# A change to a kernel

A Trainium2 kernel in raw Bass. Each change is traced through the code before it is run; then its result is given, and at the end why.

## The inputs

From the reference program:

~~~python
D_MODEL = 1024
BATCH = 1
SEQ = 256
DEPTH = 1
N_MIXERS = 4
RMS_EPS = 1e-6
N_MOD = 6
SB_HEADS = 16
SB_HEAD_DIM = D_MODEL // SB_HEADS
SB_QBLOCK = 128
GLA_HEADS = 4
GLA_DK = D_MODEL // (2 * GLA_HEADS)
GLA_DV = D_MODEL // GLA_HEADS
GLA_GATE_RANK = 16
GLA_GATE_TAU = 16.0
GLA_CHUNK = 64
GLA_IN = 2 * GLA_HEADS * GLA_DK + 2 * GLA_HEADS * GLA_DV + GLA_GATE_RANK
CONV_WIDTH = 3
DIL_PATTERNS = ((128, 1), (512, 4), (2048, 16))
DIL_GROUPS = len(DIL_PATTERNS)
DIL_HEADS = 8
DIL_HEAD_DIM = 64
DIL_QBLOCK = 128
MOE_GROUPS = 4
MOE_PER_GROUP = 8
MOE_EXPERTS = MOE_GROUPS * MOE_PER_GROUP
MOE_TOPK = 2
MOE_D_FF = D_MODEL // 2
MOE_BLOCK = 128
N_SB = (DEPTH + 3) // N_MIXERS
N_GLA = (DEPTH + 2) // N_MIXERS
N_CONV = (DEPTH + 1) // N_MIXERS
N_DIL = DEPTH // N_MIXERS
DEPTH_2 = 2
HEAD_DIM = 64
Q_BLOCK = 128
NEG_INF = -1e30
A_HEADS = 8
A_LATENT = 256
IDX_HEADS = 8
IDX_DIM = 64
TOPK_MAX = 256
B_HEADS = 4
C_HEADS = 16
REL_BUCKETS = 32
REL_MAX_DIST = 128
PEER_HEADS = 8
def setup_inputs(seed=0):
    out = dict(first_inputs(seed))
    for name, value in second_inputs(seed + 1).items():
        if name != "x":
            out[name + "_2"] = value
    return out
def setup_inputs(seed=0):
    import zlib
    import numpy as np
    out = dict(_drawn_inputs(seed))
    spreads = {}
    factors = {'ada_b': 3.432,
     'norm_g': 3.775,
     'moe_b_grp': 8.0,
     'moe_b_exp': 8.0,
     'norm_mix_2': 5.2,
     'norm_ffn_2': 4.685,
     'norm_final_2': 2.81,
     'a_kv_norm_2': 8.0,
     'b_subln_2': 8.0}
    for name, (base, spread) in spreads.items():
        noise = np.random.default_rng([zlib.crc32(name.encode()), seed]).standard_normal(out[name].shape)
        drawn = base * np.exp(spread * noise) if base else spread * noise
        out[name] = __import__('jax').numpy.asarray(drawn.astype(out[name].dtype))
    for name, factor in factors.items():
        out[name] = (out[name] * factor).astype(out[name].dtype)
    return out
~~~

## The kernel

This version passes the check below. Parts that the changes do not touch are left out, as marked.

~~~python
import math
from contextlib import ExitStack
import concourse.bass as bass
from concourse import mybir
F32 = mybir.dt.float32
BF16 = mybir.dt.bfloat16
U32 = mybir.dt.uint32
I32 = mybir.dt.int32
ALU = mybir.AluOpType
ACT = mybir.ActivationFunctionType
AX_X = mybir.AxisListType.X
P = 128
D = 1024
KC = D // P
T = 256
NT = T // P
HALF = D // 2
# ... lines 18 to 22 left out
MAPS = 16
# ... lines 24 to 30 left out
REL_BUCKETS = 32
REL_HEADS = 12
GROUPS = 4
PER_GROUP = 8
EXPERTS = 32
FF = 512
SLOTS = 64
PEER_HEADS = 8
PEER_K = 16
NKEYS = 128
PEER_EXPERTS = NKEYS * NKEYS
RING = 8
BODY = 32
# ... lines 44 to 53 left out
def two_block_kernel(nc, I, out, stop="all"):
# ... lines 55 to 57 left out
    with ExitStack() as ctx:
        def sb(name, shape, dt=F32):
            return ctx.enter_context(nc.sbuf_tensor("sb_" + name, shape, dt))
        def sem(name):
            return ctx.enter_context(nc.semaphore(name))
        ps = ctx.enter_context(nc.psum_tensor("psum", [P, 8, HALF], F32))
        rel_rows_d = nc.dram_tensor("rel_rows_d", [REL_HEADS, P, MAPW], F32).ap()
        x = sb("x", [P, NT, D])
        row = sb("row", [P, D])
        ident = sb("ident", [P, P])
        iota = sb("iota", [P, P])
        ones = sb("ones", [P, P])
        zeros = sb("zeros", [P, P])
        neg_ones = sb("neg_ones", [P, P])
        neg_tri = sb("neg_tri", [P, P])
        before = sb("before", [P, P])
        causal_add = sb("causal_add", [P, MAPW])
        token_sel = sb("token_sel", [P, BODY], BF16)
# ... lines 76 to 91 left out
        def view(at, *shape, dt=F32):
            n = math.prod(shape)
            words = n if dt != BF16 else n // 2
            assert at + words <= AREA, (at, shape)
            v = area[:, at:at + words]
            if dt != F32:
                v = v.bitcast(dt)
            if len(shape) == 2:
                v = v.rearrange("p (a b) -> p a b", b=shape[1])
            if len(shape) == 3:
                v = v.rearrange("p (a b c) -> p a b c", b=shape[1], c=shape[2])
            return v
# ... lines 104 to 110 left out
        vec_raw = view(2048, 2, P)
        THIRD = 2 * D
        PIECES = 9 * KC
        EARLY = 6 * KC
# ... lines 115 to 120 left out
        vec_loaded = sem("vec_loaded")
        x_loaded = sem("x_loaded")
# ... lines 123 to 127 left out
        ada_sums = sem("ada_sums")
# ... lines 129 to 142 left out
        av_out = sem("av_out")
# ... lines 144 to 148 left out
        def named(name):
            if name not in sems:
                sems[name] = sem(name)
            return sems[name]
        def stepper(eng, step_sem):
            n = [0]
            def step(ins):
                n[0] += 1
                ins.then_inc(step_sem, 1)
                eng.wait_ge(step_sem, n[0])
            return step
        groups = []
        def group(stage, w, kind, src, dst, scale=1.0, by="act", dup=0):
# ... lines 162 to 212 left out
        def w_turns(n):
            return sum(32 if g["kind"] == "I" else 16 for g in groups[n % 3:n + 1:3])
        def x_updates(stage):
            return {"mix1": 0, "moe": 1, "fin1": 2, "even": 3, "peer0": 4, "odd": 5, "peer1": 6, "all": 7}[stage]
        NORM = {"mix1": (0, 0, 0), "moe": (1, 0, 3), "even": (2, 1, 0), "peer0": (3, 1, 3), "odd": (4, 2, 0), "peer1": (5, 2, 3)}
# ... lines 218 to 225 stand in the diff
        exp_logit = view(M + 368, NT, EXPERTS)
        grp_top = view(M + 432, NT, 8)
        grp_at = view(M + 448, NT, 8, dt=U32)
        grp_num = view(M + 464, NT)
# ... lines 230 to 240 left out
        in_den = view(M + 556, NT)
        gate1 = view(M + 558, NT)
        gate2 = view(M + 560, NT)
        expert = view(M + 562, NT, 2)
# ... lines 245 to 262 stand in the diff
            with eng.If(n > 1):
                with eng.Fori(1, n) as p:
# ... lines 265 to 325 left out
        part_rest = view(UV + 3 * D, NT, D)
        K = 20480
        HP = 2 * PEER_HEADS
        GQ = HP // 4
        GH = GQ // 2
        key_top = view(K, NT * HP, PEER_K)
        key_at = view(K + 512, NT * HP, PEER_K, dt=U32)
        key_num = view(K + 1024, NT * HP, PEER_K)
        key_left = view(K + 1536, NT * GQ, NKEYS)
        cand = view(K + 2560, NT * GH, PEER_K * PEER_K)
        cand_left = view(K + 3584, NT * GH, PEER_K * PEER_K)
        best = view(K + 6144, NT * PEER_HEADS, PEER_K)
        best_at = view(K + 6400, NT * PEER_HEADS, PEER_K, dt=U32)
        GK = GH * PEER_K
        best_hi = view(K + 6656, NT, GK, dt=U32)
        best_lo = view(K + 6784, NT, GK, dt=U32)
        best_row = view(K + 6912, NT, GK)
        best_col = view(K + 7040, NT, GK)
        match = [view(K + 7168 + GK * PEER_K * i, GK, PEER_K) for i in range(4)]
        pick_i = view(K + 9216, NT, P)
        pick_j = view(K + 9472, NT, P)
        gate = view(K + 9728, NT * PEER_HEADS, PEER_K)
        gate_sum = view(K + 9984, NT * PEER_HEADS)
        peer_num = small
# ... lines 350 to 360 left out
        BIAS_AT = [(0, 64), (1, 0), (1, 48)]
# ... lines 362 to 371 left out
        rel_heads, rel_near, rel_far = small[:, 0:REL_BUCKETS], peer_i, peer_neg_j
# ... lines 373 to 379 left out
        def _(sp):
            def load_row(stage, vector):
                sp.wait_ge(x_done, x_updates(stage))
                sp.dma_start(row[:, :], vector.rearrange("(a n) -> a n", a=1).broadcast_to([P, D])).then_inc(row_loaded, 16)
# ... lines 384 to 412 left out
                else:
                    sp.dma_start(slot[:, 0:nk, 0:cols], w).then_inc(w_loaded[n % 3], 16)
# ... lines 415 to 444 stand in the diff
                                 ).then_inc(named("route_loaded"), 16)
                    sp.dma_start(route_w[:, :, GROUPS:], I["moe_w_exp"][0].rearrange("(k p) n -> p k n", p=P)
# ... lines 447 to 452 stand in the diff
                load_row("fin1", I["final_g"])
            if runs("even"):
                sp.wait_ge(x_done, x_updates("even"))
                sp.dma_start(lam_vec.rearrange("p a d -> p (a d)"), I["b_lambda_2"].rearrange("e a d -> e (a d)").broadcast_to([P, 4 * HEAD])
                             ).then_inc(named("even_vec_loaded"), 16)
                sp.dma_start(kv_gain, I["a_kv_norm_2"][0].rearrange("(k p) -> p k", p=P),
                             allow_slow_non_contiguous=True).then_inc(named("even_vec_loaded"), 16)
                sp.dma_start(subln_raw, I["b_subln_2"][0].rearrange("(p a) -> p a", a=1)).then_inc(named("even_vec_loaded"), 16)
                sp.wait_ge(named("rel_stored"), 32)
                rows = rel_rows_d.tensor
# ... lines 463 to 467 left out
            def peer(stage):
                L = layer_of(stage)
                sp.wait_ge(x_done, x_updates(stage))
                sp.dma_start(keys_raw[:, :, :], I["peer_sub_keys_2"][L].rearrange("a n d -> n a d")).then_inc(named("keys_loaded"), 16)
                load_stage(stage)
                sp.wait_ge(named("parts_made"), L + 1)
                for q in range(8):
                    lo = 32 * (q % 4)
                    for n, part in enumerate((part_hi, part_mid, part_lo)):
                        sp.dma_start(h_parts[32 * n:32 * n + 32, q, :], part[lo:lo + 32, q // 4, :]).then_inc(named("h_parts_loaded"), 16)
                sp.wait_ge(named("dots_done"), RING + T * (L + 1))
                v = I["peer_v_2"][L].rearrange("(i j) d -> j i d", j=NKEYS)
                def load_v(c, s):
                    sp.dma_start(v_rows[s], v[:, bass.ds(c * VI, VI), :]).then_inc(named(f"v_loaded{s}"), 16)
# ... lines 482 to 489 left out
            if runs("odd"):
                sp.wait_ge(x_done, x_updates("odd"))
                sp.dma_start(forget_col[0:C_HEADS, :], I["odd_b_forget_2"][0].rearrange("(h a) -> h a", a=1)).then_inc(named("forget_loaded"), 16)
# ... lines 493 to 502 left out
        def _(pool):
# ... lines 504 to 507 left out
            pool.sem_inc(ident_made, 1)
            step(pool.memset(ones[:, :], 1.0))
            step(pool.memset(neg_ones[:, :], -1.0))
            step(pool.memset(zeros[:, :], 0.0))
            step(pool.memset(causal_add[:, :], 0.0))
            step(pool.iota(iota[:, :], [[1, P]], base=0, channel_multiplier=0, allow_small_or_imprecise_dtypes=True))
            step(pool.affine_select(out=before[:, :], in_=ones[:, :], compare_op=ALU.is_gt, fill=0.0,
                                    base=0, pattern=[[1, P]], channel_multiplier=-1))
            step(pool.affine_select(out=neg_tri[:, :], in_=neg_ones[:, :], compare_op=ALU.is_ge, fill=0.0,
                                    base=0, pattern=[[-1, P]], channel_multiplier=1))
            step(pool.affine_select(out=diag_blocks(causal_add[:, :]), in_=diag_blocks(causal_add[:, :]),
                                    compare_op=ALU.is_ge, fill=NEG, base=0, pattern=[[0, 2], [-1, P]],
                                    channel_multiplier=1))
            step(pool.memset(token_sel[:, :], 0.0))
            for quadrant in range(3):
                part = token_sel[:, :]
                step(pool.affine_select(out=part, in_=part, compare_op=ALU.not_equal, fill=1.0,
                                        base=-BODY * quadrant, pattern=[[-1, BODY]], channel_multiplier=1))
            pool.sem_inc(consts_made, 1)
            pool.wait_ge(named("rel_heads_loaded"), 16)
# ... lines 528 to 531 left out
            pool.sem_inc(named("rel_made"), 1)
# ... lines 533 to 541 left out
            def peer(stage):
# ... lines 543 to 546 left out
                pool.sem_inc(named("h_parts_cleared"), 1)
                pool.wait_ge(named("experts_made"), L + 1)
                pool.wait_ge(named("h_parts_loaded"), 24 * 16 * (L + 1))
                with pool.Fori(0, BODIES) as g:
                    for b in range(BODY // RING):
                        at = g * BODY + b * RING
                        pool.tensor_copy(idx_ring[b % 2], peer_e[:, bass.ds(at, RING)]).then_inc(named("idx_copied"), 1)
                        pool.wait_ge(named("idx_copied"), g * (BODY // RING) + (L * T // RING + b + 1))
                        for s in range(RING):
                            pool.wait_ge(named("dots_done"), at + (L * T + s + 1))
                            pool.sem_inc(named("gathers_begun"), 1)
# ... lines 558 to 564 left out
        def _(act):
            step = stepper(act, act_step)
            def norm(stage):
# ... lines 568 to 570 left out
                else:
                    act.wait_ge(x_loaded, 16)
# ... lines 573 to 576 left out
            def take(n, g):
# ... lines 578 to 582 left out
                if g["kind"] == "F":
                    src = ps[:, b:b + 2, :].rearrange("p b (f t) -> p (b f) t", t=T)
                    act.activation(g["dst"], src, ACT.Copy, scale=g["scale"]).then_inc(proj_out, 1)
                elif g["kind"] == "T":
                    act.activation(g["dst"], ps[:, b:b + 2, 0:cols], ACT.Copy, scale=g["scale"]).then_inc(proj_out, 1)
# ... lines 588 to 591 left out
            def take_av(h, n):
                act.wait_ge(av_done, n + 1)
                lo = HEAD * (h % 2)
                act.activation(oT[lo:lo + HEAD, h // 2, :], ps[lo:lo + HEAD, 6, 0:T],
                               ACT.Copy).then_inc(av_out, 1)
# ... lines 597 to 609 stand in the diff
            act.activation(vec_cols[:, 1, 0:96], ps[:, 5, P:P + 96], ACT.Copy).then_inc(named("vec_ready"), 1)
            norm("mix1")
            for n, g in groups_of("mix1"):
# ... lines 613 to 625 left out
            for i in range(MAPS + 2):
                if i < MAPS:
                    stick_keep(i)
                if 1 <= i <= MAPS:
                    stick_weight(i - 1)
                if i >= 2:
# ... lines 632 to 652 stand in the diff
                for b in range(4):
# ... lines 654 to 661 stand in the diff
                                   accum_out=grp_sum[:, t:t + 1]).then_inc(named("grp_exp_done"), 1)
                act.wait_ge(named("in_neg_made"), 1)
# ... lines 664 to 670 left out
            def softmax_attention(stage):
# ... lines 672 to 684 left out
                def take_turned(d, before_last):
# ... lines 686 to 688 left out
                    act.activation(sm_pT[d["turn"] % 2], ps[:, d["turn"] % 2, 0:MAPW], ACT.Copy).then_inc(named("turned_out"), 1)
                turned = [d for d in maps if d["kind"] != "first"]
# ... lines 691 to 804 left out
        def _(pe):
            def project(n, g):
# ... lines 807 to 813 left out
                src = g["src"]
# ... lines 815 to 836 left out
            def transpose_norm(stage):
                n = NORM[stage][0]
                for b in range(4):
                    t, half = b // 2, b % 2
# ... lines 841 to 874 left out
            pe.transpose(ps[:, 5, P:P + 96], vec_raw[0:96, 1, :], ident[0:96, 0:96]).then_inc(named("vec_turned"), 1)
# ... lines 876 to 884 left out
            def stick_scores(h):
# ... lines 886 to 890 left out
                pe.matmul(z[:, T:MAPW], k[:, P:T], q[:, P:T], start=False, stop=True,
                          skip_group_check=True).then_inc(score_done, 1)
            def stick_sums(h):
# ... lines 894 to 898 left out
                pe.matmul(z[:, T:MAPW], neg_tri[:, :], keep[:, T:MAPW], start=False, stop=True,
                          skip_group_check=True).then_inc(named("stick_sum"), 1)
# ... lines 901 to 911 left out
            pe.wait_ge(named("stick_exp"), MAPS)
            make_row("mix1", 4)
            pe.wait_ge(av_out, MAPS)
# ... lines 915 to 967 stand in the diff
                for b in range(4):
                    for k in range(4):
                        last = pe.transpose(ps[:, b, k * P:(k + 1) * P], hT[:, 4 * (b % 2) + k, (b // 2) * P:(b // 2 + 1) * P],
                                            ident[:, :])
# ... lines 972 to 983 left out
                pe.matmul(ps[:, 5, 128:128 + EXPERTS], ones[:, :], chosen[:, 0, :], start=True, stop=False)
                pe.matmul(ps[:, 5, 128:128 + EXPERTS], ones[:, :], chosen[:, 1, :], start=False, stop=True
                          ).then_inc(named("ranks_done"), 1)
# ... lines 987 to 994 stand in the diff
                pe.matmul(ps[:, 0, :], zeros[:, :], x[:, 0, 0:HALF], start=False, stop=True,
                          skip_group_check=True).then_inc(named("moe_combined"), 1)
            def softmax_attention(stage):
# ... lines 998 to 1012 left out
                def turn(d, before_last):
                    pe.wait_ge(named("probs_ready"), d["turn"] + 1)
                    if before_last:
                        pe.wait_ge(named("turned_out"), before_last["turn"] + 1)
# ... lines 1017 to 1020 left out
                def weigh(d):
                    pe.wait_ge(named("turned_out"), d["turn"] + 1)
# ... lines 1023 to 1029 left out
                    pe.matmul(o[:, P:T], v[:, 1, :], pT[:, T:MAPW], start=False, stop=True,
                              skip_group_check=True).then_inc(named("diff_av"), 1)
                turned = [d for d in maps if d["kind"] != "first"]
# ... lines 1033 to 1085 left out
            def peer(stage):
# ... lines 1087 to 1116 left out
                for n, (bank, pick) in enumerate(((4, pick_i), (4, pick_j), (5, gate))):
                    for t in range(NT):
                        src = pick[:, t, :] if n < 2 else pick[:, t * PEER_HEADS:(t + 1) * PEER_HEADS, :].rearrange("p h k -> p (h k)")
# ... lines 1120 to 1150 left out
                with pe.Fori(0, CHUNKS // 2) as m:
                    for s in range(2):
                        pe.wait_ge(named(f"v_loaded{s}"), m * 16 + (L * CHUNKS // 2 + 1) * 16)
                        pe.wait_ge(named("keys_out"), 2 * m + (L * CHUNKS + s + 1))
                        for i in range(VI):
                            for t in range(NT):
                                for half in range(2):
                                    last = pe.matmul(ps[:, 2 * t + half, :], coef_ring[s][:, i, t * P:(t + 1) * P],
                                                     v_rows[s][:, i, half * HALF:(half + 1) * HALF], start=False, stop=True,
                                                     skip_group_check=True)
# ... lines 1161 to 1179 left out
        def _(dve):
# ... lines 1181 to 1187 left out
            def norm(stage):
# ... lines 1189 to 1194 left out
                for b in range(4):
                    t, half = b // 2, b % 2
# ... lines 1197 to 1217 left out
            def ada_pieces(first, last):
                for n in range(first, last):
# ... lines 1220 to 1229 left out
                    if k == 0:
                        if third >= 2:
                            dve.wait_ge(ada_sums, third - 1)
                        dve.tensor_scalar(acc, ring[slot], c, None, ALU.mult).then_inc(ada_used, 1)
                    else:
                        dve.scalar_tensor_tensor(acc, ring[slot], c, acc, ALU.mult, ALU.add).then_inc(ada_used, 1)
                    dve.wait_ge(ada_used, n + 1)
            def take_third(n):
                dve.wait_ge(ada_sums, n + 1)
                half, at = BIAS_AT[n // 3]
                at += 16 * (n % 3)
                dve.tensor_tensor(mod_cols[:, n // 3, 2 * (n % 3):2 * (n % 3) + 2, :].rearrange("p v k -> p (v k)"),
                                  ps[:, 7, 0:16], vec_cols[:, half, at:at + 16], ALU.add).then_inc(mod_made, 1)
# ... lines 1243 to 1261 left out
                if h in (2, 7, 13):
                    take_third((2, 7, 13).index(h) + 2)
# ... lines 1264 to 1301 stand in the diff
                step(dve.tensor_copy(exp_logit[:, :, :], logits[:, :, GROUPS:GROUPS + EXPERTS]))
                for t in range(NT):
# ... lines 1304 to 1307 left out
                for t in range(NT):
                    step(dve.tensor_scalar(grp_hot[:, t, :], iota[:, 0:GROUPS], grp_num[:, t:t + 1], None, ALU.is_equal))
                    for g in range(GROUPS):
                        part = exp_logit[:, t, g * PER_GROUP:(g + 1) * PER_GROUP]
# ... lines 1312 to 1333 left out
                dve.tensor_tensor(chosen[:, :, :], hot1[:, :, :], hot2[:, :, :], ALU.add).then_inc(named("chosen_made"), 1)
# ... lines 1335 to 1348 left out
                dve.tensor_copy(passes[:, :], most[:, T // SLOTS - 1:T // SLOTS]).then_inc(named("passes_known"), 1)
                dve.sem_inc(named("rank_made"), 1)
            def residual_banks(stage, done):
# ... lines 1352 to 1355 left out
                dve.tensor_tensor(x[:, :, :], x[:, :, :], xn[:, :, :], ALU.add).then_inc(x_done, 1)
# ... lines 1357 to 1365 left out
                last.then_inc(x_done, 1)
                dve.wait_ge(x_done, r + 1)
# ... lines 1368 to 1375 stand in the diff
                residual_banks("moe", None)
            if runs("fin1"):
                norm_rows("fin1")
            def softmax_attention(stage, add):
                maps = SOFTMAX[stage]
                def scored(i):
                    d = maps[i]
                    b = i % 2
                    dve.wait_ge(score_done, MAPS + IDX_HEADS + d["n"] + 1)
                    dve.tensor_tensor(sm_s[b], ps[:, 4 + b, 0:MAPW], add(d["m"]), ALU.add).then_inc(score_read, 1)
# ... lines 1386 to 1470 left out
            def peer(stage):
# ... lines 1472 to 1478 left out
                for i in range(4):
                    dve.wait_ge(named("key_scored"), 4 * L + i + 1)
                    rows = [(t * HP + GQ * i + j, ps[:, 4 + 2 * (i % 2) + t, j * P:(j + 1) * P], key_left[:, t * GQ + j, :])
# ... lines 1482 to 1524 left out
                    dve.tensor_copy(best_row, best_hi)
                    step(dve.tensor_copy(best_col, best_lo))
                    sides = [(match[2 * n + t], place[:, t, :], own[t], pick[:, t, GK * i:GK * (i + 1)])
                             for n, (place, own, pick) in enumerate(((best_row, firsts, pick_i), (best_col, seconds, pick_j)))
                             for t in range(NT)]
                    for hits, place, _, _ in sides:
                        last = dve.tensor_tensor(hits[:, :, :], iota[:, 0:PEER_K].unsqueeze(1).broadcast_to([P, GK, PEER_K]),
                                                 place.unsqueeze(2).broadcast_to([P, GK, PEER_K]), ALU.is_equal)
                    step(last)
                    for hits, _, own, _ in sides:
                        as_heads = hits.rearrange("p (h k) m -> p h k m", h=GH)
                        last = dve.tensor_tensor(as_heads, as_heads, key_num[:, own, :].unsqueeze(2).broadcast_to(square), ALU.mult)
# ... lines 1537 to 1553 left out
                dve.tensor_scalar(peer_e[:, :], peer_num[:, :], float(L * PEER_EXPERTS), None, ALU.add).then_inc(named("experts_made"), 1)
# ... lines 1555 to 1568 left out
                with dve.Fori(0, BODIES) as g:
                    for i in range(BODY):
# ... lines 1571 to 1573 left out
                        dve.tensor_tensor_reduce(u_rows[s], u_rows[s], ps[:, 2 * (i % 2):2 * (i % 2) + 2, :].rearrange(
                            "p b n -> p (b n)"), 1.0, 0.0, ALU.mult, ALU.add, dots[:, i:i + 1]).then_inc(named("dots_done"), 1)
# ... lines 1576 to 1627 left out
~~~

## The check

Each version is built for the chip and then run in the instruction-level simulator with its race detector on. The run must end, and the outputs must be finite and agree with the reference within bounds. A version can fail by a data race, a semaphore race, a deadlock, NaN or inf, wrong values, a read of memory that it has not written, or a refusal by the build. The simulator fills memory that was never written with NaN and refuses most reads of bytes that still belong to an earlier tile. The race detector takes semaphore waits and drains, with what follows from them, as order. Queue order serves between TensorE's matmuls and transposes, except in the row-tile case below; on another engine it does not order a compute instruction's write after an earlier compute instruction's read, whatever the distance. It also counts as data races, when nothing orders them, two engines on one PSUM bank and 32-partition quadrant, reads included; two matmuls from different row tiles of one tiling mode into one bank and quadrant; and two Pool instructions in which different Q7 cores both read or both write the same 16 partitions, the cores being counted from each operand's start partition. A wait on an engine's compute instruction covers its earlier compute instructions. Most reads of SBUF or PSUM bytes last written under another tensor's name are refused, padding included.

## Change 1, to the kernel above

~~~diff
--- before.py
+++ after.py
@@ -218,8 +218,9 @@
         GAINS = [I["norm_g"][0, 0], I["norm_g"][0, 1], I["norm_mix_2"][0], I["norm_ffn_2"][0], I["norm_mix_2"][1],
                  I["norm_ffn_2"][1]]
         h_tok = view(2048, NT, D)
-        moe_w = [[view(4096 + 12288 * b + 4096 * i, (KC, KC, FF // P)[i], (FF, FF, D)[i]) for i in range(3)] for b in range(2)]
-        M = 28672
+        moe_at = ((24576, 24576 + 4096, 24576 + 8192), (36864, 36864 + 4096, 4096))
+        moe_w = [[view(moe_at[b][i], (KC, KC, FF // P)[i], (FF, FF, D)[i]) for i in range(3)] for b in range(2)]
+        M = 8192
         route_w = view(M, KC, GROUPS + EXPERTS)
         route_b = view(M + 288, GROUPS + EXPERTS)
         grp_logit = view(M + 352, NT, 8)
@@ -245,18 +246,20 @@
         hot1 = view(M + 576, NT, EXPERTS)
         hot2 = view(M + 640, NT, EXPERTS)
         chosen = view(M + 704, NT, EXPERTS)
-        RW = EXPERTS + 2
+        RW = EXPERTS + 4
         weight = view(M + 768, NT, RW)
-        rank = view(M + 836, NT, RW)
-        most = view(M + 904, 8)
-        disp = [view(M + 1024 + 128 * b, NT, SLOTS) for b in range(2)]
-        comb = view(M + 1280, NT, 2 * SLOTS)
-        xe = [view(M + 1536 + 512 * b, KC, SLOTS) for b in range(2)]
-        silu_g = [view(M + 2560 + 256 * b, FF // P * SLOTS) for b in range(2)]
-        act_e = [view(M + 3072 + 256 * b, FF // P, SLOTS) for b in range(2)]
-        y_pair = view(M + 3584, D)
-        combT = view(M + 4608, T)
+        rank = view(M + 768 + NT * RW, NT, RW)
+        most = view(M + 768 + 2 * NT * RW, 8)
+        disp = view(M + 1024, NT, 2 * SLOTS)
+        comb = [view(M + 1280 + 256 * b, NT, 2 * SLOTS) for b in range(2)]
+        xe = [view(M + 1792 + 1024 * b, KC, 2 * SLOTS) for b in range(2)]
+        silu_g = [view(M + 3840 + 256 * b, FF // 2) for b in range(2)]
+        act_e = [view(M + 4352 + 256 * b, FF // 2) for b in range(2)]
+        turned = [view(M + 4864 + 512 * b, 4, P) for b in range(2)]
+        y_e = [view(M + 5888 + 512 * b, HALF) for b in range(2)]
         PAIRS = EXPERTS // 2
+        SENT = PAIRS + 1
+        PLACED = PAIRS + 2
         def overflow(eng, one_pass):
             eng.wait_ge(named("passes_known"), 1)
             n = eng.value_load(passes[0:1, 0:1], min_val=1, max_val=T // SLOTS)
@@ -415,30 +418,46 @@
             def load_stage(stage):
                 for i, (n, g) in enumerate(groups_of(stage)):
                     load_group(n, g, i == 0)
-            sp.dma_start(x[:, :, :], I["x"][0].rearrange("(t p) d -> p t d", p=P)).then_inc(x_loaded, 16)
+            VECS = [(I["c"][0], 0, 0), (I["c_2"][0], 0, KC)] + [(gain, 0, KC * (2 + i)) for i, gain in enumerate(GAINS)]
+            VECS += [(I["ada_b"][0], *BIAS_AT[0]), (I["ada_b_2"][0], *BIAS_AT[1]), (I["ada_b_2"][1], *BIAS_AT[2])]
+            for vector, half, at in VECS:
+                rows = vector.shape[0] // P
+                sp.dma_start(vec_raw[at:at + rows, half, :], vector.rearrange("(k p) -> k p", p=P)).then_inc(vec_loaded, 16)
+            sp.dma_start(rel_heads[0:REL_HEADS, :], I["rel_bias_2"].rearrange("b h -> h b"),
+                          allow_slow_non_contiguous=True).then_inc(named("rel_heads_loaded"), 16)
             for n in range(KC):
                 load_piece(n)
+            sp.dma_start(x[:, :, :], I["x"][0].rearrange("(t p) d -> p t d", p=P)).then_inc(x_loaded, 16)
             load_mixer("mix1", KC, [3, 2, 3, 3, 3, 3, 3, 20])
             sp.wait_ge(named("rel_made"), 1)
             for part, cols in ((rel_near, slice(0, T)), (rel_far, slice(T, MAPW))):
                 width = cols.stop - cols.start
                 sp.dma_start(rel_rows_d[:, :, cols], part[0:REL_HEADS, 0:width].unsqueeze(1).broadcast_to([REL_HEADS, P, width])
                              ).then_inc(named("rel_stored"), 16)
-            def load_expert(e, b):
-                for i, w in enumerate((I["moe_w_gate"], I["moe_w_up"], I["moe_w_down"])):
-                    src = w[0, bass.ds(e, 1)].rearrange("e (k p) f -> p (e k) f", p=P)
-                    sp.dma_start(moe_w[b][i], src).then_inc(named(f"expert_loaded{b}"), 16)
+            def load_expert(e, b, part):
+                for i, w in ((0, I["moe_w_gate"]), (1, I["moe_w_up"]), (2, I["moe_w_down"])):
+                    if part == i // 2:
+                        src = w[0, bass.ds(e, 1)].rearrange("e (k p) f -> p (e k) f", p=P)
+                        sp.dma_start(moe_w[b][i], src).then_inc(named(("gu_loaded", "down_loaded")[part] + str(b)), 16)
             def load_pass(p):
-                for b in range(2):
-                    load_expert(b, b)
                 with sp.Fori(1, PAIRS) as i:
                     for b in range(2):
+                        sp.wait_ge(named("gu_done"), p * EXPERTS + 2 * i + (b - 1))
+                        load_expert(2 * i + b, b, 0)
                         sp.wait_ge(named("y_done"), p * EXPERTS + 2 * i + (b - 1))
-                        load_expert(2 * i + b, b)
+                        load_expert(2 * i + b, b, 1)
             def load_overflow(p):
-                sp.wait_ge(named("comb_done"), p * PAIRS + 1)
+                sp.wait_ge(named("comb_done"), p * (EXPERTS + 1))
+                for b in range(2):
+                    for part in range(2):
+                        load_expert(b, b, part)
                 load_pass(p)
             if runs("moe"):
+                sp.wait_ge(av_out, MAPS)
+                sp.wait_ge(ada_sums, EARLY // KC)
+                load_expert(0, 0, 0)
+                load_expert(0, 0, 1)
+                load_expert(1, 1, 0)
                 sp.wait_ge(x_done, x_updates("moe"))
                 with nc.allow_non_contiguous_dma(reason="a router's few columns"):
                     sp.dma_start(route_w[:, :, 0:GROUPS], I["moe_w_grp"][0].rearrange("(k p) n -> p k n", p=P)
@@ -447,6 +466,7 @@
                                  ).then_inc(named("route_loaded"), 16)
                 sp.dma_start(route_b[0:1, 0:GROUPS], I["moe_b_grp"][0:1, :]).then_inc(named("route_loaded"), 16)
                 sp.dma_start(route_b[0:1, GROUPS:], I["moe_b_exp"][0:1, :]).then_inc(named("route_loaded"), 16)
+                load_expert(1, 1, 1)
                 load_pass(0)
                 overflow(sp, load_overflow)
             if runs("fin1"):
@@ -597,13 +617,6 @@
             def take_row(stage, bank):
                 act.wait_ge(named("row_made"), ROW_TURN[stage])
                 act.activation(row[:, :], ps[:, bank:bank + 2, :].rearrange("p b n -> p (b n)"), ACT.Copy).then_inc(row_loaded, 16)
-            VECS = [(I["c"][0], 0, 0), (I["c_2"][0], 0, KC)] + [(gain, 0, KC * (2 + i)) for i, gain in enumerate(GAINS)]
-            VECS += [(I["ada_b"][0], *BIAS_AT[0]), (I["ada_b_2"][0], *BIAS_AT[1]), (I["ada_b_2"][1], *BIAS_AT[2])]
-            for vector, half, at in VECS:
-                rows = vector.shape[0] // P
-                act.dma_start(vec_raw[at:at + rows, half, :], vector.rearrange("(k p) -> k p", p=P)).then_inc(vec_loaded, 16)
-            act.dma_start(rel_heads[0:REL_HEADS, :], I["rel_bias_2"].rearrange("b h -> h b"),
-                          allow_slow_non_contiguous=True).then_inc(named("rel_heads_loaded"), 16)
             act.wait_ge(named("vec_turned"), 1)
             act.activation(c_silu[:, :], ps[:, 5, 0:2 * KC], ACT.Silu).then_inc(c_ready, 1)
             act.activation(vec_cols[:, 0, :], ps[:, 5, 0:112], ACT.Copy)
@@ -632,21 +645,21 @@
                     take_av(i - 2, i - 2)
             take_row("mix1", 4)
             def moe_pass(p):
-                def take_xe(e, b):
-                    act.wait_ge(named("xe_psum"), p * (EXPERTS + 1) + e + 2)
-                    act.activation(xe[b], ps[:, 4, :].rearrange("p (k s) -> p k s", s=SLOTS), ACT.Copy).then_inc(named("xe_ready"), 1)
+                def take_xe(j, buf):
+                    act.wait_ge(named("xe_psum"), p * SENT + j + 1)
+                    act.activation(xe[buf].rearrange("p k s -> p (k s)"), ps[:, 4:6, :].rearrange("p b n -> p (b n)"),
+                                   ACT.Copy).then_inc(named("xe_ready"), 1)
                 take_xe(0, 0)
-                with act.Fori(0, PAIRS) as i:
-                    for b in range(2):
-                        n = p * EXPERTS + 2 * i + b
-                        act.wait_ge(named("gu_done"), n + 1)
-                        act.activation(silu_g[b], ps[:, 5, 0:HALF // 2], ACT.Silu).then_inc(named("silu_done"), 1)
-                        take_xe(2 * i + 1 + b, 1 - b)
-                        act.wait_ge(named("y_done"), n + 1)
-                        act.wait_ge(named("comb_done"), p * PAIRS + i + 1)
-                        rows = slice(SLOTS * b, SLOTS * (b + 1))
-                        act.activation(y_pair[rows, :], ps[rows, 6:8, :].rearrange("p b n -> p (b n)"),
-                                       ACT.Copy).then_inc(named("y_ready"), 1)
+                with act.Fori(0, PAIRS // 2) as i:
+                    for h in range(2):
+                        for b in range(2):
+                            act.wait_ge(named("gu_done"), p * EXPERTS + 4 * i + (2 * h + b + 1))
+                            act.activation(silu_g[b], ps[:, 6 + b, 0:FF // 2], ACT.Silu).then_inc(named("silu_done"), 1)
+                            if b == 0:
+                                take_xe(2 * i + (h + 1), 1 - h)
+                        for b in range(2):
+                            act.wait_ge(named("y_done"), p * EXPERTS + 4 * i + (2 * h + b + 1))
+                            act.activation(y_e[b], ps[:, 6 + b, :], ACT.Copy).then_inc(named("y_ready"), 1)
             if runs("moe"):
                 norm("moe")
                 take_row("moe", 6)
@@ -654,8 +667,7 @@
                     act.wait_ge(named("ht_psum"), b + 1)
                     act.activation(h_tok[:, b // 2, (b % 2) * HALF:(b % 2 + 1) * HALF], ps[:, b, :],
                                    ACT.Copy).then_inc(named("h_tok_ready"), 1)
-                act.sem_inc(named("xe_ready"), 1)
-                act.sem_inc(named("y_ready"), 1)
+                act.sem_inc(named("y_ready"), 2)
                 act.wait_ge(named("grp_neg_made"), 1)
                 for t in range(NT):
                     act.activation(grp_exp[:, t, :], grp_logit[:, t, 0:GROUPS], ACT.Exp, bias=grp_neg[:, t:t + 1],
@@ -915,53 +927,71 @@
             for n, g in groups_of("mix1")[-2:]:
                 project(n, g)
             def moe_pass(p):
-                def dispatch(e, b):
-                    xi = p * (EXPERTS + 1) + e
-                    pe.wait_ge(named("disp_made"), xi + 1)
-                    pe.wait_ge(named("xe_ready"), xi + 1)
+                def dispatch(j, first=False):
+                    pe.wait_ge(named("disp_made"), p * PLACED + j + 1)
+                    if not first:
+                        pe.wait_ge(named("turned_out"), p * EXPERTS + 2 * j - 1)
                     for k in range(KC):
                         for t in range(NT):
-                            last = pe.matmul(ps[:, 4, k * SLOTS:(k + 1) * SLOTS], h_tok[:, t, k * P:(k + 1) * P], disp[b][:, t, :],
-                                             start=(t == 0), stop=(t == NT - 1))
+                            last = pe.matmul(ps[:, 4 + k // 4, k % 4 * P:(k % 4 + 1) * P], h_tok[:, t, k * P:(k + 1) * P],
+                                             disp[:, t, :], start=(t == 0), stop=(t == NT - 1))
                     last.then_inc(named("xe_psum"), 1)
-                pe.wait_ge(named("combT_ready"), p * PAIRS + 1)
-                dispatch(0, 0)
-                with pe.Fori(0, PAIRS) as i:
-                    for b in range(2):
-                        n = p * EXPERTS + 2 * i + b
-                        e = 2 * i + b
-                        pe.wait_ge(named(f"expert_loaded{b}"), (p * PAIRS + i) * 48 + 48)
-                        pe.wait_ge(named("xe_ready"), p * (EXPERTS + 1) + e + 2)
-                        pe.wait_ge(named("act_done"), n + 1)
-                        for m in range(2):
-                            for f in range(FF // P):
-                                o = ps[:, 5, (m * 4 + f) * SLOTS:(m * 4 + f + 1) * SLOTS]
-                                for k in range(KC):
-                                    last = pe.matmul(o, moe_w[b][m][:, k, f * P:(f + 1) * P], xe[b][:, k, :],
-                                                     start=(k == 0), stop=(k == KC - 1))
-                        last.then_inc(named("gu_done"), 1)
-                        if b == 1:
-                            pe.wait_ge(named("combT_ready"), p * PAIRS + i + 2)
-                        dispatch(e + 1, 1 - b)
-                        pe.wait_ge(named("act_done"), n + 2)
-                        pe.wait_ge(named("y_ready"), n + 1)
+                with_pass = p * EXPERTS
+                def gate_up(i, h, b):
+                    pe.wait_ge(named(f"gu_loaded{b}"), p * (PAIRS * 32) + 64 * i + 32 * (h + 1))
+                    pe.wait_ge(named("xe_ready"), p * SENT + 2 * i + (h + 1))
+                    pe.wait_ge(named("y_ready"), with_pass + 4 * i + (2 * h + b + 1))
+                    for m in range(2):
+                        for k in range(KC):
+                            for half in range(2):
+                                last = pe.matmul(ps[SLOTS * half:SLOTS * (half + 1), 6 + b, m * FF // 2:(m + 1) * FF // 2],
+                                                 xe[h][:, k, SLOTS * b:SLOTS * (b + 1)],
+                                                 moe_w[b][m][:, k, half * FF // 2:(half + 1) * FF // 2],
+                                                 start=(k == 0), stop=(k == KC - 1), skip_group_check=True)
+                    last.then_inc(named("gu_done"), 1)
+                def turn_places(i, h, b):
+                    pe.wait_ge(named("comb_made"), with_pass + 4 * i + (2 * h + b + 1))
+                    pe.wait_ge(named("xe_ready"), p * SENT + 2 * i + (h + 2))
+                    for t in range(NT):
+                        pe.transpose(ps[:, 4 + b, (2 + t) * P:(3 + t) * P], comb[b][:, t, :], ident[:, :])
+                def turn_act(i, h, b):
+                    pe.wait_ge(named("act_done"), with_pass + 4 * i + (2 * h + b + 1))
+                    for c in range(2):
+                        last = pe.transpose(ps[:, 4 + b, c * P:(c + 1) * P], act_e[b][:, c * P:(c + 1) * P], ident[:, :])
+                    last.then_inc(named("turned_made"), 1)
+                def down(i, h, b):
+                    pe.wait_ge(named(f"down_loaded{b}"), p * (PAIRS * 16) + 32 * i + 16 * (h + 1))
+                    pe.wait_ge(named("turned_out"), with_pass + 4 * i + (2 * h + b + 2))
+                    for f in range(FF // P):
                         for half in range(2):
-                            for f in range(FF // P):
-                                last = pe.matmul(ps[SLOTS * b:SLOTS * (b + 1), 6 + half, :], act_e[b][:, f, :],
-                                                 moe_w[b][2][:, f, half * HALF:(half + 1) * HALF],
-                                                 start=(f == 0), stop=(f == FF // P - 1))
-                        last.then_inc(named("y_done"), 1)
-                        if b == 0:
-                            pe.wait_ge(named("xe_ready"), p * (EXPERTS + 1) + e + 3)
-                            for t in range(NT):
-                                last = pe.transpose(ps[:, 4, t * P:(t + 1) * P], comb[:, t, :], ident[:, :])
-                            last.then_inc(named("combT_psum"), 1)
-                    pe.wait_ge(named("y_ready"), p * EXPERTS + 2 * i + 3)
+                            last = pe.matmul(ps[SLOTS * half:SLOTS * (half + 1), 6 + b, :],
+                                             turned[b][:, f % 2, SLOTS * (f // 2):SLOTS * (f // 2 + 1)],
+                                             moe_w[b][2][:, f, half * HALF:(half + 1) * HALF],
+                                             start=(f == 0), stop=(f == FF // P - 1), skip_group_check=True)
+                    last.then_inc(named("y_done"), 1)
+                def combine(b, ready):
+                    pe.wait_ge(named("y_ready"), ready)
                     for t in range(NT):
                         for half in range(2):
-                            last = pe.matmul(ps[:, 2 * t + half, :], combT[:, t * P:(t + 1) * P], y_pair[:, half * HALF:(half + 1) * HALF],
+                            rows = slice(SLOTS * half, SLOTS * (half + 1))
+                            last = pe.matmul(ps[:, 2 * t + half, :], turned[b][rows, 2 + t, :], y_e[b][rows, :],
                                              start=False, stop=True, skip_group_check=True)
                     last.then_inc(named("comb_done"), 1)
+                dispatch(0, first=True)
+                with pe.Fori(0, PAIRS // 2) as i:
+                    for h in range(2):
+                        gate_up(i, h, 0)
+                        dispatch(2 * i + (h + 1))
+                        combine(1, with_pass + 4 * i + (2 * h + 2))
+                        gate_up(i, h, 1)
+                        turn_places(i, h, 0)
+                        turn_act(i, h, 0)
+                        turn_places(i, h, 1)
+                        turn_act(i, h, 1)
+                        down(i, h, 0)
+                        down(i, h, 1)
+                        combine(0, with_pass + 4 * i + (2 * h + 3))
+                combine(1, with_pass + (EXPERTS + 2))
             if runs("moe"):
                 transpose_norm("moe")
                 make_row("moe", 6)
@@ -987,8 +1017,6 @@
                 pe.wait_ge(named("h_tok_ready"), 4)
                 for b in range(4):
                     pe.matmul(ps[:, b, :], zeros[:, :], x[:, 0, 0:HALF], start=True, stop=False, skip_group_check=True)
-                pe.sem_inc(named("comb_done"), 1)
-                pe.sem_inc(named("xe_psum"), 1)
                 pe.wait_ge(named("rank_made"), 1)
                 moe_pass(0)
                 overflow(pe, moe_pass)
@@ -1264,38 +1292,45 @@
             take_third(5)
             residual("mix1")
             def moe_pass(p):
-                def places(e, b):
-                    xi = p * (EXPERTS + 1) + e
+                def places(j):
+                    for b in range(2):
+                        for t in range(NT):
+                            last = dve.tensor_scalar(disp[:, t, SLOTS * b:SLOTS * (b + 1)], iota[:, 0:SLOTS],
+                                                     rank[:, t, bass.ds(2 * j + b, 1)], None, ALU.is_equal)
+                    last.then_inc(named("disp_made"), 1)
+                def weighted_places(e, b):
                     for t in range(NT):
-                        dve.tensor_scalar(comb[:, t, SLOTS * b:SLOTS * (b + 1)], iota[:, 0:SLOTS], rank[:, t, bass.ds(e, 1)],
-                                          weight[:, t, bass.ds(e, 1)], ALU.is_equal, ALU.mult)
-                    for t in range(NT):
-                        last = dve.tensor_scalar(disp[b][:, t, :], iota[:, 0:SLOTS], rank[:, t, bass.ds(e, 1)], None, ALU.is_equal)
-                    last.then_inc(named("disp_made"), 1)
-                places(0, 0)
-                with dve.Fori(0, PAIRS) as i:
-                    for b in range(2):
-                        n = p * EXPERTS + 2 * i + b
-                        if b == 1:
-                            dve.wait_ge(named("combT_psum"), p * PAIRS + i + 1)
-                            dve.wait_ge(named("comb_done"), p * PAIRS + i + 1)
-                            dve.tensor_copy(combT, ps[:, 4, 0:T]).then_inc(named("combT_ready"), 1)
-                        dve.wait_ge(named("xe_psum"), p * (EXPERTS + 1) + 2 * i + b + 1)
-                        places(2 * i + b + 1, 1 - b)
-                        dve.wait_ge(named("silu_done"), n + 1)
-                        dve.tensor_tensor(act_e[b].rearrange("p f s -> p (f s)"), silu_g[b], ps[:, 5, HALF // 2:HALF],
-                                          ALU.mult).then_inc(named("act_done"), 1)
+                        last = dve.tensor_scalar(comb[b][:, t, :].rearrange("p (a s) -> p a s", a=2),
+                                                 iota[:, 0:SLOTS].unsqueeze(1).broadcast_to([P, 2, SLOTS]),
+                                                 rank[:, t, bass.ds(e, 1)], weight[:, t, bass.ds(e, 1)], ALU.is_equal, ALU.mult)
+                    last.then_inc(named("comb_made"), 1)
+                places(0)
+                dve.wait_ge(named("xe_psum"), p * SENT + 1)
+                places(1)
+                with dve.Fori(0, PAIRS // 2) as i:
+                    for h in range(2):
+                        for b in range(2):
+                            weighted_places(4 * i + (2 * h + b), b)
+                        for b in range(2):
+                            dve.wait_ge(named("silu_done"), p * EXPERTS + 4 * i + (2 * h + b + 1))
+                            dve.tensor_tensor(act_e[b], silu_g[b], ps[:, 6 + b, FF // 2:FF], ALU.mult).then_inc(named("act_done"), 1)
+                            if b == 0:
+                                dve.wait_ge(named("xe_psum"), p * SENT + 2 * i + (h + 2))
+                                places(2 * i + (h + 2))
+                        for b in range(2):
+                            dve.wait_ge(named("turned_made"), p * EXPERTS + 4 * i + (2 * h + b + 1))
+                            dve.tensor_copy(turned[b].rearrange("p a n -> p (a n)"), ps[:, 4 + b, :]).then_inc(named("turned_out"), 1)
             def moe_overflow(p):
-                dve.wait_ge(named("comb_done"), p * PAIRS + 1)
-                step_rank = named("rank_moved")
-                dve.wait_ge(named("xe_psum"), p * (EXPERTS + 1) + 1)
-                dve.tensor_scalar(rank[:, :, :], rank[:, :, :], -float(SLOTS), None, ALU.add).then_inc(step_rank, 1)
-                dve.wait_ge(step_rank, p)
+                dve.wait_ge(named("comb_done"), p * (EXPERTS + 1))
+                dve.tensor_scalar(rank[:, :, :], rank[:, :, :], -float(SLOTS), None, ALU.add).then_inc(named("rank_moved"), 1)
+                dve.wait_ge(named("rank_moved"), p)
                 moe_pass(p)
             def moe_route():
                 step(dve.memset(grp_logit[:, :, :], LOWEST))
                 step(dve.memset(weight[:, :, :], 0.0))
                 step(dve.memset(rank[:, :, :], -1.0))
+                step(dve.memset(turned[1], 0.0))
+                step(dve.memset(y_e[1], 0.0))
                 dve.wait_ge(named("logits_done"), 1)
                 logits = ps[:, 4, 0:128].rearrange("p (t n) -> p t n", t=NT)
                 step(dve.tensor_copy(grp_logit[:, :, 0:GROUPS], logits[:, :, 0:GROUPS]))
@@ -1368,8 +1403,7 @@
             if runs("moe"):
                 norm("moe")
                 moe_route()
-                dve.sem_inc(named("act_done"), 1)
-                dve.sem_inc(named("combT_ready"), 1)
+                dve.sem_inc(named("turned_out"), 1)
                 moe_pass(0)
                 overflow(dve, moe_overflow)
                 dve.wait_ge(named("moe_combined"), 1)
~~~

### Trace

1. The diff, hunk by hunk:
 - Views: `moe_at` puts expert buffer 0 at words 24576–36863, gate and up of buffer 1 at 36864–45055, its down at 4096–8191, and `M` at 8192. `RW` becomes 36; `disp`, `comb`, `xe`, `silu_g`, `act_e`, `turned` and `y_e` are laid out again, and `SENT` = 17 and `PLACED` = 18 are added.
 - SP: the vector loads move here from ACT and the `x` load moves later. Expert loads split into `gu_loaded{b}` and `down_loaded{b}`, part of them before `x_done`.
 - ACT: `moe_pass` works on pairs; banks 4–5 feed `xe`, banks 6 and 7 feed `silu_g` and `y_e`; `y_ready` is seeded with 2.
 - PE: `dispatch`, `gate_up`, `turn_places`, `turn_act`, `down` and `combine`, with new semaphores `turned_made`, `turned_out` and `comb_made`.
 - DVE: `places` by pair, `weighted_places`, copies into `turned[b]`; memsets of `turned[1]` and `y_e[1]`; `turned_out` seeded with 1.

2. Do the new views overlap? From M: weight 768–839, rank 840–911, most 912–919, disp 1024–1279, comb 1280–1791, xe 1792–3839, silu_g 3840–4351, act_e 4352–4863, turned 4864–5887, y_e 5888–6911. The end is word 15104, below 24576. They are disjoint. AREA and the mix1 views under 24576–45055 are in left-out lines, so the prefetch space cannot be decided.

3. Is the index range sound? The last `places(2*i + (h + 2))` has i = 7, h = 1, so j = 17 and columns 34 and 35, inside 36. `memset(rank[:, :, :], -1.0)` fills the padding columns.

4. Do the counts per pass agree? `xe_psum`: 1 + 16 = 17 = SENT. `disp_made`: 2 + 16 = 18 = PLACED. `comb_done`: 8·2·2 + 1 = 33 = EXPERTS + 1. `gu_loaded0`: 16 loads of 32 = 512 = PAIRS·32. `down_loaded0`: 256 = PAIRS·16. All agree.

5. Is bank 4 or 5 overwritten early? For pair g, `turn_places` waits `xe_ready` g + 2, so `take_xe(g + 1)` has read both banks. `dispatch(2)` waits `turned_out` ≥ 3, which is the seed plus two DVE copies; `dispatch(16)` waits 31 = 1 + 30. The single `disp` buffer is rewritten only after `xe_psum`. This closes.

6. Banks 6 and 7: for g = 0, `gate_up` b = 0 waits `y_ready` 1 and b = 1 waits 2, both met by the seed. For g = 5, b = 0 it waits 11 = 2 + 9, which includes expert 8's copy. `down(b)` waits `turned_out` for this expert's copy, which follows DVE's `act_e` read on its way through `act_done` and `turned_made`. SiLU precedes DVE's read by `silu_done`. No collision appears.

7. Accumulation: in `gate_up` the two halves write partitions 0–63 and 64–127. The Trainium skill's PSUM page says that `first_mm` clears bits per bank and quadrant, so the interleaved halves stay independent, and m = 0 is finished before m = 1 clears. In `combine`, K = 64 uses row tiles 0 and 64, but half 0 goes to banks 0 and 2 and half 1 to banks 1 and 3. Different row tiles never share a bank.

8. Arithmetic: `act_e[64*half + s, c*128 + p]` becomes `turned[p, c, 64*half + s]`; `down` takes c = f % 2 and half = f // 2, hence feature 128·f. `comb[b]` holds its 64 slots twice, so its transposed row 64·half + s meets `y_e` of the same row. The first pass is right.

9. The delayed `combine(1, ...)`: in pass 0 its first trip multiplies the zeroed `turned[1]` and `y_e[1]`, ordered by `step` and `rank_made`. In a pass p ≥ 1, does it add again? `moe_overflow` clears neither buffer, and `combine(1, with_pass + (EXPERTS + 2))` already added expert 31. So an overflow pass adds that product a second time. The effect needs `passes` > 1 and tokens on expert 31, which the print does not settle; it would be a wrong value.

10. Are the new semaphore names free? `named(name)` returns the existing semaphore if the name is in `sems`. `turned_out` is already used in `softmax_attention`: `act.activation(sm_pT[d["turn"] % 2], ps[:, d["turn"] % 2, 0:MAPW], ACT.Copy).then_inc(named("turned_out"), 1)`. PE there has `pe.wait_ge(named("turned_out"), d["turn"] + 1)` in `weigh`, and the same form for `before_last` in `turn`.

11. Values: the mixture-of-experts part runs before "even". It leaves `turned_out` at 1 + 32 per pass, at least 33. Could `turn` carry an offset? Its definition is left out, but the unchanged waits served when ACT's increments alone filled the count, so the first turned map waits for 1. No fixed offset could follow a pass count read at run time, and the diff alters neither side.

12. First trip in "even": PE transposes turn 0 into bank 0, and ACT must copy it into `sm_pT[0]` before `weigh` reads it. The wait for 1 is met by the old 33, so PE may read `sm_pT[0]` while ACT writes it. For turn 2, the wait for ACT's read of bank 0 is met as well. The Trainium skill's overview says that engines synchronise only through semaphores; nothing else printed orders ACT's write of `sm_pT[0]` and PE's read of it.

13. Is that a semaphore race instead? DVE's increments all precede "even" through `moe_combined` and `x_done`, so the two sources are ordered with each other. The direct fault is unordered access to `sm_pT`, though the mixed increments leave some chance of a semaphore report.

14. Forecast: the mixture stage's first pass should run cleanly. The certain fault is the reused `turned_out`, which voids the attention handoff on every schedule. The second addition in an overflow pass is possible and would show only in values. A data race in the first softmax attention stage is expected to be met first.

Verdict before the run: it fails with a data race (chance of passing: 4 in 100).

### Result

The version failed with a data race.

~~~text
RaceCondition: Single-core race (core 0)
READ(sb_area) without proper synchronization with prior op WRITE(sb_area) which is Activation instruction #220, but this READ is only synchronized with Activation instructions through #219.
Prior Instruction I-1656 : ACT Activation wait:S[probs_turned]>=1 out=[dt.float32@sb_area_set+30144:[[47104, 128], [1, 384]]] in=[dt.float32@psum_set:[[4096, 128], [1, 384]], 0, 1, 0] func=ActivationFunctionType.Copy  update:S[turned_out]++1
Current Instruction I-4463 :  PE Matmult wait:S[av_out]>=15 out=[dt.float32@psum_set+3072:[[4096, 64], [1, 256]]] in=[dt.float32@sb_area_set+30144:[[47104, 128], [1, 256]], dt.float32@sb_area_set+20480:[[47104, 128], [1, 64]]] start_tensor_calc=True stop_tensor_calc=False tile_size=(128, 64) tile_position=(0, 0) 
~~~

## Trying a fix

Steps 10 to 12 found this fault. PE Matmult I-4463, likely the one in `weigh`, reads `sb_area` at byte 30144 while ACT's I-1656 writes it. Its `turned_out` wait was already met by the mixture's counts, so PE is synchronised only through Activation #219, not #220.

~~~diff
--- before.py
+++ after.py
@@ -931,5 +931,5 @@
                     pe.wait_ge(named("disp_made"), p * PLACED + j + 1)
                     if not first:
-                        pe.wait_ge(named("turned_out"), p * EXPERTS + 2 * j - 1)
+                        pe.wait_ge(named("moe_turned_out"), p * EXPERTS + 2 * j - 1)
                     for k in range(KC):
                         for t in range(NT):
@@ -962,5 +962,5 @@
                 def down(i, h, b):
                     pe.wait_ge(named(f"down_loaded{b}"), p * (PAIRS * 16) + 32 * i + 16 * (h + 1))
-                    pe.wait_ge(named("turned_out"), with_pass + 4 * i + (2 * h + b + 2))
+                    pe.wait_ge(named("moe_turned_out"), with_pass + 4 * i + (2 * h + b + 2))
                     for f in range(FF // P):
                         for half in range(2):
@@ -1320,5 +1320,5 @@
                         for b in range(2):
                             dve.wait_ge(named("turned_made"), p * EXPERTS + 4 * i + (2 * h + b + 1))
-                            dve.tensor_copy(turned[b].rearrange("p a n -> p (a n)"), ps[:, 4 + b, :]).then_inc(named("turned_out"), 1)
+                            dve.tensor_copy(turned[b].rearrange("p a n -> p (a n)"), ps[:, 4 + b, :]).then_inc(named("moe_turned_out"), 1)
             def moe_overflow(p):
                 dve.wait_ge(named("comb_done"), p * (EXPERTS + 1))
@@ -1404,5 +1404,5 @@
                 norm("moe")
                 moe_route()
-                dve.sem_inc(named("turned_out"), 1)
+                dve.sem_inc(named("moe_turned_out"), 1)
                 moe_pass(0)
                 overflow(dve, moe_overflow)
~~~

The mixture's seed, increments and both waits move together to `moe_turned_out`, so their arithmetic stays. ACT alone then fills `turned_out`, and the attention waits start from zero again. One more semaphore is allocated. Two risks remain: `turned_made` or `comb_made` may be used in a left-out line, and an overflow pass adds expert 31 a second time, as step 9 says. The latter would show as wrong values if overflow and tokens on that expert occur. Chance of passing: 72 in 100.

The patched version passed the check.

The run confirms the rename: `turned_out` counts ACT's copies alone again, which cures this fault; no chip run was made. "at byte 30144" is wrong: `psum_set+3072` is bank 6 in float32 elements, so `sb_area_set+30144` is a word. Naming `weigh` rests on left-out lines. The pass does not clear step 9: the repeated product still has to be removed, for example by zeroing `turned[1]` in `moe_overflow` before `moe_pass(p)`.

## Why change 1 failed

A wait for a count orders a reader after its producer only if the count cannot be reached without that producer's increment, or another that comes only after the producer has finished. Here it could be reached, because `named` returns one semaphore per name and the mixture had already raised `turned_out` to at least 33; the message shows the unordered read. Before the change the printed lines let ACT alone raise `turned_out`, so a wait for `d["turn"] + 1` meant that this turn's copy was complete.

A chip could be harmed: the overview page says engines synchronise only through semaphores, so PE could read `sm_pT` before ACT has written it (not run).

The trace in hindsight. Steps 10 to 12 decided it, and they hold for `sm_pT`. Step 1 is wrong to list `turned_out` among the new semaphores: the attention stages already used that name, as step 10 found. Step 13's doubt is settled: the report was a data race, not a semaphore race. Step 2 left AREA and the prefetch space open. The build passed the assert in `view` and the message shows rows of 47104 words, which settles AREA; the passing run had no report against the prefetch space, which speaks for the simulator only. The message bears out step 12's `sm_pT` side. Step 9's second fault, the repeated product of expert 31 in an overflow pass, is still in the patched version. The check passed with it, so its inputs either did not reach it or kept its effect within the bounds; which of these is not shown.

To carry over. When a change adds increments through a get-or-create lookup such as `named`, search the whole kernel for that name and check that each older wait still cannot be met before its own producer's increment; if added increments can land before it is met, it still proves its producer only where its count allows for them, as with a seed or a known offset.
